# A change to a kernel

A Trainium2 kernel in raw Bass. Each change is traced through the code before it is run; then its result is given, and at the end why.

## The inputs

From the reference program:

~~~python
D_MODEL = 1024
BATCH = 1
SEQ = 256
DEPTH = 1
MOBA_HEADS = 8
MOBA_HEAD_DIM = 64
MOBA_WIDTH = MOBA_HEADS * MOBA_HEAD_DIM
MOBA_BLOCK = 256
MOBA_TOPK = 3
MOBA_QCHUNK = 16
HGRN_HEADS = 4
HGRN_EXPAND = 128
HGRN_HEAD_DIM = 128
HGRN_WIDTH = HGRN_HEADS * HGRN_EXPAND
HGRN_CHUNK = 64
IN_SIZES = (MOBA_WIDTH, MOBA_WIDTH, MOBA_WIDTH,
            HGRN_WIDTH, HGRN_WIDTH, HGRN_WIDTH, HGRN_WIDTH,
            D_MODEL, D_MODEL)
IN_COLS = sum(IN_SIZES)
PEER_HEADS = 8
PEER_NKEYS = 128
PEER_EXPERTS = PEER_NKEYS * PEER_NKEYS
PEER_KEY_DIM = 128
PEER_HALF = PEER_KEY_DIM // 2
PEER_TOPK = 16
PEER_TOKEN_CHUNK = 512
DEEPNORM_ALPHA = (2.0 * DEPTH) ** 0.25
DEEPNORM_BETA = (8.0 * DEPTH) ** -0.25
LN_EPS = 1e-5
RMS_EPS = 1e-6
kernel_name = "hybrid_moba_hgrn2_peer_deepnorm_adaln"
F32 = jnp.float32
_drawn_inputs = setup_inputs
def setup_inputs(seed: int = 0) -> dict:
    key = jax.random.key(seed)
    ks = jax.random.split(key, 20)
    D, L = D_MODEL, DEPTH
    n = jax.random.normal
    return {
        'x': n(ks[0], (BATCH, SEQ, D), F32),
        'c': n(ks[1], (BATCH, D), F32),
        'w_ada': n(ks[2], (L, D, 6 * D), F32) * (0.5 * D ** -0.5),
        'b_ada': n(ks[3], (L, 6 * D), F32) * 0.01,
        'w_in': n(ks[4], (L, D, IN_COLS), F32) * D ** -0.5,
        'w_branch_a': n(ks[5], (L, MOBA_WIDTH, D), F32) * (MOBA_WIDTH ** -0.5 * DEEPNORM_BETA),
        'w_branch_b': n(ks[6], (L, HGRN_WIDTH, D), F32) * (HGRN_WIDTH ** -0.5 * DEEPNORM_BETA),
        'w_out': n(ks[7], (L, D, D), F32) * (D ** -0.5 * DEEPNORM_BETA),
        'hgrn_lb': 1.0 + 0.1 * n(ks[8], (L + 1, HGRN_WIDTH), F32),
        'hgrn_norm_g': 1.0 + 0.01 * n(ks[9], (L, HGRN_WIDTH), F32),
        'ln1_g': 1.0 + 0.01 * n(ks[10], (L, D), F32),
        'ln1_b': 0.01 * n(ks[11], (L, D), F32),
        'peer_wq': n(ks[12], (L, D, PEER_HEADS * PEER_KEY_DIM), F32) * D ** -0.5,
        'peer_subkeys': n(ks[13], (L, PEER_HEADS, 2, PEER_NKEYS, PEER_HALF), F32) * PEER_HALF ** -0.5,
        'peer_u': n(ks[14], (L, PEER_EXPERTS, D), F32) * D ** -0.5,
        'peer_v': n(ks[15], (L, PEER_EXPERTS, D), F32) * DEEPNORM_BETA,
        'ln2_g': 1.0 + 0.01 * n(ks[16], (L, D), F32),
        'ln2_b': 0.01 * n(ks[17], (L, D), F32),
    }
def setup_inputs(seed=0):
    import zlib
    import numpy as np
    out = dict(_drawn_inputs(seed))
    spreads = {}
    factors = {'b_ada': 5.304,
     'hgrn_lb': 23.841,
     'hgrn_norm_g': 200.0,
     'ln1_g': 66.909,
     'ln1_b': 66.349,
     'ln2_g': 194.414,
     'ln2_b': 188.271,
     'w_branch_a': 2.78}
    for name, (base, spread) in spreads.items():
        noise = np.random.default_rng([zlib.crc32(name.encode()), seed]).standard_normal(out[name].shape)
        drawn = base * np.exp(spread * noise) if base else spread * noise
        out[name] = __import__('jax').numpy.asarray(drawn.astype(out[name].dtype))
    for name, factor in factors.items():
        out[name] = (out[name] * factor).astype(out[name].dtype)
    return out
~~~

## The kernel

This version passes the check below. Parts that the changes do not touch are left out, as marked.

~~~python
from contextlib import ExitStack
import concourse.bass as bass
from concourse import mybir
P = 128
F32 = mybir.dt.float32
F32R = mybir.dt.float32r
U32 = mybir.dt.uint32
I32 = mybir.dt.int32
ALU = mybir.AluOpType
ACT = mybir.ActivationFunctionType
AX = mybir.AxisListType.X
T = 256
TT = T // P
D = 1024
KC = D // P
HEADS = 8
DH = 64
HG = 4
# ... lines 19 to 26 left out
NEG = -3.0e38
# ... lines 28 to 34 left out
FIRST = 6
FW = 256 * FIRST
UP = 2 * (NA - FIRST)
# ... lines 38 to 42 left out
ADA_W, ADA_SLOTS = 1024, 4
ADA_TILES = 3 * KC
CHUNK_SLOTS = 3
# ... lines 46 to 49 left out
def used(b, h=1):
    return 2 * (b - FIRST) + h + 1
def evac_count(b):
    mine = b in DVE_EVAC
    return sum(1 for x in range(b + 1) if (x in DVE_EVAC) == mine)
def ada_at(b):
# ... lines 56 to 62 stand in the diff
    assert first >= ADA_TILES
    return out
def layer(nc, xT_d, x_d, c_d, ada1_d, w_ada_d, b_cols_d, b_ada_d, w1_d, ws_d, lb_d, norm_g_d, ln1_g_d, ln1_b_d, ln1_cols_d,
          keys_d, u_d, v_d, ln2_g_d, ln2_b_d, x1_d, out_d):
    with ExitStack() as ctx:
# ... lines 68 to 70 left out
        def sem(name):
            return ctx.enter_context(nc.semaphore(name))
# ... lines 73 to 77 left out
        SM, AR = 16384, 17408
        small_at = [SM]
        def small(name, n, dt=F32):
            at = small_at[0]
            small_at[0] += -(-n // 8) * 8
            assert small_at[0] <= AR
            return sb(name, at, [n], dt)
        ident = small("ident", P)
        iota = small("iota", P)
        c_col = small("c_col", KC)
        c_sig = small("c_sig", KC)
        sc_col = small("sc_col", KC)
        ones_col = small("ones_col", 1)
        ones_pp = small("ones_pp", P)
        lb_raw = small("lb_raw", 2 * HG)
        lb_max = small("lb_max", HG)
        lb_e = small("lb_e", 2 * HG)
        lb_col = small("lb_col", HG)
        om_lb = small("om_lb", HG)
        mod1 = small("mod1", 2 * KC)
        b_cols = small("b_cols", 2 * KC)
        mod2 = small("mod2", 2 * KC)
        decay = small("decay", HG * NCH)
        rmax = small("rmax", 2 * TT)
        rsum = small("rsum", 2 * TT)
        rinv = small("rinv", 2 * TT)
# ... lines 104 to 110 stand in the diff
        mv = small("mv", TT * 2)
        std = small("std", TT)
        rstd = small("rstd", TT)
        shift1 = small("shift1", 1)
        shift = small("shift", 1)
        gsum = small("gsum", TT * PH)
        ginv = small("ginv", TT * PH)
        raw1 = [sb(f"raw1_{s}", AR + 11264 + FW * s, [FW]) for s in range(CHUNK_SLOTS)]
        hi1 = [sb(f"hi1_{s}", AR + 3072 + FW * s, [FW], F32R) for s in range(2)]
        lo1 = [sb(f"lo1_{s}", AR + (6144, 32768)[s], [FW], F32R) for s in range(2)]
        ada1 = [sb(f"ada1_{s}", AR + (0, 8192, 19456)[s], [KC, 2 * P]) for s in range(CHUNK_SLOTS)]
        part = [sb(f"part{s}", AR + 31232 + 512 * s, [2, 2 * P]) for s in range(2)]
# ... lines 123 to 142 left out
        xT = sb("xT", AR + 17408, [KC, T])
        sig_a = sb("sig_a", AR + 17408, [KC, T])
        sig_b = sb("sig_b", AR + 19456, [KC, T])
        ada = sb("ada", AR + 21504, [ADA_SLOTS, ADA_W])
        acc = sb("acc", AR + 25600, [2, 2 * ADA_W])
# ... lines 148 to 155 left out
        gt1 = sb("gt1", AR + 10240, [D])
# ... lines 157 to 184 left out
        x1_b = sb("x1_b", E0, [TT, D])
        gt2_b = sb("gt2_b", E0 + 2048, [D])
        ln2_g = sb("ln2_g", E0 + 3072, [D])
        ln2_b = sb("ln2_b", E0 + 4096, [D])
        z2 = sb("z2", E0 + 5120, [TT, D])
        ln1_g = sb("ln1_g", E0 + 7168, [D])
        ln1_b = sb("ln1_b", E0 + 8192, [D])
        ada2 = [sb(f"ada2_{s}", AR + 12288 + 1024 * s, [D]) for s in range(2)]
        gt2_acc = [sb(f"gt2_acc{s}", AR + 10240 + 1024 * s, [D]) for s in range(2)]
# ... lines 194 to 197 left out
        px = [bank("px0"), bank("px1"), bank("px2"), bank("px3")]
        p1 = [pw[1], pv[0], pv[1], px[1], px[2], px[3]]
        def acc_bank(b):
            return p1[b] if b < FIRST else pw[b % 2]
        iota_p = pv[0][:, 0:P]
        top_b = pv[0][:, P:P + TOPK]
        top_f = pv[0][:, P + TOPK:P + 3 * TOPK].rearrange("p (a k) -> p a k", a=2)
        pos2 = pv[0][:, P + 3 * TOPK:P + 5 * TOPK].bitcast(U32).rearrange("p (a k) -> p a k", a=2)
        raw_landed = [sem(f"raw_landed{s}") for s in range(RING)]
# ... lines 207 to 215 stand in the diff
        hi1_ready, lo1_ready, part_ready, mod1_done, h_hi_ready, h_lo_ready, chunk_used, first_done = (sem(s) for s in (
            "hi1_ready", "lo1_ready", "part_ready", "mod1_done", "h_hi_ready", "h_lo_ready", "chunk_used", "first_done"))
        sum_chain, b_cols_ready, mod1_copied = sem("sum_chain"), sem("b_cols_ready"), sem("mod1_copied")
        ada2_landed = [sem(f"ada2_landed{s}") for s in range(2)]
        gt2_summed, gt2_bias_landed, gt2_done, gt2_added = (sem(s) for s in (
# ... lines 221 to 229 stand in the diff
        f_ready, lf_ready, d_ready, e_ready, qk_ready = (sem(s) for s in (
            "f_ready", "lf_ready", "d_ready", "e_ready", "qk_ready"))
        aT_done, aT_copied, aT_ready = sem("aT_done"), sem("aT_copied"), sem("aT_ready")
        kl_done, kl_ready = sem("kl_done"), sem("kl_ready")
        ds_done, state_ready = sem("ds_done"), sem("state_ready")
        o_done, o_copied, ss_ready, rms_ready, yb_ready, ybT_done = (sem(s) for s in (
# ... lines 236 to 241 stand in the diff
        x_landed, keys_cleared, keys_landed = sem("x_landed"), sem("keys_cleared"), sem("keys_landed")
        var_ready, std_ready, x1_ready, x1T_done, h2f_ready = (sem(s) for s in (
# ... lines 244 to 269 left out
        def _(sp):
            def load_piece(m):
                if m >= RING:
                    sp.wait_ge(lo_ready, m - RING + 1)
                sp.dma_start(raw[:, m % RING], piece_src(m)).then_inc(raw_landed[m % RING], 16)
            def load_block(b):
                load_piece(2 * (b - FIRST))
                load_piece(2 * (b - FIRST) + 1)
            def load_ada1(c):
# ... lines 279 to 297 stand in the diff
                    sp.wait_ge(ada_done, t - ADA_SLOTS + 1)
# ... lines 299 to 319 stand in the diff
            for b in range(FIRST + 2, NA):
                load_block(b)
                for t in ada_at(b):
                    load_ada(t)
                if b == BRANCH + 2:
# ... lines 325 to 330 stand in the diff
                        q = slice(half * DH, (half + 1) * DH)
                        sp.dma_start(keys[q, :, half * NK:(half + 1) * NK], keys_d[q]).then_inc(keys_landed, 16)
            for m in range(UP, VP + NK):
                load_piece(m)
                r = m - VP
                if GT2_LOAD <= r < GT2_LOAD + 4 * KC and (r - GT2_LOAD) % 4 == 0:
                    k = (r - GT2_LOAD) // 4
                    if k == 0:
                        sp.wait_ge(piece_used, VP + GT2_ROW)
                    if k >= 2:
                        sp.wait_ge(gt2_summed, k - 1)
                    sp.dma_start(ada2[k % 2][:, :], w_ada_d[k * P:(k + 1) * P, 3 * D:4 * D]).then_inc(ada2_landed[k % 2], 16)
            for half in range(2):
                q = slice(half * 512, (half + 1) * 512)
                sp.wait_ge(z2_ready, half + 1)
                sp.dma_start(out_d[P:2 * P, q], z2[:, 1, q]).then_inc(out_done, 16)
            sp.wait_ge(out_done, 32)
        @block.gpsimd
        def _(pool):
            n = [0]
            def link(ins):
                n[0] += 1
                ins.then_inc(pool_chain, 1)
                pool.wait_ge(pool_chain, n[0])
            def split_lo(m):
                pool.wait_ge(hi_ready, m + 1)
                nc.gpsimd.tensor_tensor(w_lo[:, m % RING], raw[:, m % RING], w_hi[:, m % RING].bitcast(F32), ALU.subtract) \
                    .then_inc(lo_ready, 1)
            nc.gpsimd.memset(ones_pp[:, :], 1.0)
# ... lines 360 to 370 left out
            link(nc.gpsimd.iota(iota[:, :].bitcast(I32), pattern=[[1, P]], base=0, channel_multiplier=0))
            nc.gpsimd.tensor_copy(iota[:, :], iota[:, :].bitcast(I32)).then_inc(consts, 1)
# ... lines 373 to 380 stand in the diff
                                    compare_op=ALU.is_ge, fill=0.0, base=0,
                                    pattern=[[0, TT * HG], [1, P]], channel_multiplier=-1).then_inc(aT_ready, 1)
# ... lines 383 to 389 left out
            for m in range(UP, VP):
                split_lo(m)
# ... lines 392 to 394 left out
            pool.dma_start(ln1_g[:, :], ln1_g_d.partition_broadcast(P)).then_inc(x1_back, 16)
            pool.dma_start(ln1_b[:, :], ln1_b_d.partition_broadcast(P)).then_inc(x1_back, 16)
            pool.dma_start(gt2_b[:, :], b_ada_d[0:1, 5 * D:6 * D].rearrange("a n -> (a n)").partition_broadcast(P)) \
                .then_inc(gt2_bias_landed, 16)
            pool.dma_start(ln2_g[:, :], ln2_g_d.partition_broadcast(P)).then_inc(end_landed, 16)
            pool.dma_start(ln2_b[:, :], ln2_b_d.partition_broadcast(P)).then_inc(end_landed, 16)
            pool.wait_ge(end_landed, 32)
            for half in range(2):
                q = slice(half * 512, (half + 1) * 512)
# ... lines 404 to 406 left out
                nc.gpsimd.tensor_tensor(z2[:, 0, q], z2[:, 0, q], ln2_b[:, q], ALU.add).then_inc(z2_scaled, 1)
# ... lines 408 to 411 left out
        def _(act):
            def copy(out, in_, **kw):
                return nc.scalar.activation(out, in_, ACT.Copy, **kw)
            def split_hi(m):
                act.wait_ge(raw_landed[m % RING], 16 * (m // RING + 1))
                if m >= RING:
                    act.wait_ge(piece_used, m - RING + 1)
                copy(w_hi[:, m % RING], raw[:, m % RING]).then_inc(hi_ready, 1)
# ... lines 420 to 438 stand in the diff
                last.then_inc(mod1_copied, 1)
                act.wait_ge(mod1_copied, c + 1)
                for out in (a_hi, xT):
                    last = nc.scalar.activation(out[:, c], xT[:, c], ACT.Identity, scale=mod1[:, 2 * c + 1:2 * c + 2],
                                                bias=mod1[:, 2 * c:2 * c + 1])
# ... lines 444 to 449 stand in the diff
            split_block(FIRST)
            split_block(FIRST + 1)
            for e in range(FIRST):
# ... lines 453 to 455 left out
                if e < HQ:
                    nc.scalar.activation(lf[:, r * 512:(r + 1) * 512], src[:, :], ACT.Sigmoid).then_inc(act_took, 1)
                elif e < HI:
                    nc.scalar.activation(qh[:, r * 512:(r + 1) * 512], src[:, :], ACT.Sigmoid).then_inc(sig_done, 1)
                else:
                    copy(vh[:, :, r * 256:(r + 1) * 256], src[:, :].rearrange("p (a n) -> p a n", a=TT)).then_inc(act_took, 1)
            for b in range(FIRST + 2, NA):
# ... lines 463 to 467 left out
                if VA <= e < VA + 2:
                    r = e - VA
                    copy(va[:, :, r * 256:(r + 1) * 256], pw[s][:, :].rearrange("p (a n) -> p a n", a=TT)).then_inc(act_took, 1)
                if HGATE <= e < HGATE + 2:
                    r = e - HGATE
                    nc.scalar.activation(sgh[:, :, r * 256:(r + 1) * 256], pw[s][:, :].rearrange("p (a n) -> p a n", a=TT),
                                         ACT.Sigmoid).then_inc(sig_done, 1)
                for lo, dst, scale in ((QA, qT, DH ** -0.5), (KA, kT, 1.0)):
                    if lo <= e < lo + 2:
                        r = e - lo
                        copy(dst[:, 2 * r:2 * r + 2], pw[s][:, :].rearrange("p (c t) -> p c t", c=2), scale=scale) \
                            .then_inc(act_took, 1)
                for lo, dst in ((GA, sig_a), (GB, sig_b)):
                    if lo <= e < lo + 4:
                        r = e - lo
                        copy(dst[:, 2 * r:2 * r + 2], pw[s][:, :].rearrange("p (c t) -> p c t", c=2)).then_inc(act_took, 1)
# ... lines 484 to 486 left out
                if b == 9:
                    act.wait_ge(d_ready, 2)
                    nc.scalar.activation(k_e[:, :], q_e[:, :], ACT.Exp, scale=-1.0).then_inc(act_chain, 1)
# ... lines 490 to 505 left out
                if b == 15:
                    for t, src in enumerate((pv[1], px[3])):
                        act.wait_ge(kl_done, t + 1)
                        copy(kl_nat[:, t], src[:, :].rearrange("p (h t) -> p h t", h=HG)).then_inc(kl_ready, 1)
                if b == 19:
                    for t, src in enumerate((px[3], pv[0])):
                        act.wait_ge(o_done, t + 1)
                        copy(o_nat[:, t], src[:, :]).then_inc(o_copied, 1)
# ... lines 514 to 523 left out
                if 0 <= h < HEADS:
# ... lines 525 to 527 left out
                    copy(pT[:, :], px[1][:, 0:3 * P]).then_inc(pT_ready, 1)
# ... lines 529 to 531 left out
                for h in range(1, HEADS, 2):
                    if b == h + 15:
                        act.wait_ge(pv_done, h + 1)
                        copy(yaT[:, h // 2], px[2][:, 0:T]).then_inc(ya_copied, 1)
# ... lines 536 to 540 left out
                if b == 22:
                    act.wait_ge(ya_copied, HEADS // 2)
                    copy(y_hi[:, 0:4], yaT[:, :, :]).then_inc(act_hi, 1)
# ... lines 544 to 548 left out
                if BRANCH <= e < BRANCH + 4:
                    r = e - BRANCH
                    act.wait_ge(mix_ready, r + 1)
                    copy(m_hi[:, 2 * r:2 * r + 2], mix[:, :].rearrange("p (c t) -> p c t", c=2)).then_inc(m_hi_ready, 1)
# ... lines 553 to 555 left out
                if e == WOUT + 3:
# ... lines 557 to 564 left out
                    def h2_hi(t, half):
                        q = slice(half * 4, half * 4 + 4)
                        copy(a_hi[:, q, t * P:(t + 1) * P], h2f[:, q, t * P:(t + 1) * P]).then_inc(h2_hi_ready, 1)
# ... lines 568 to 621 left out
            def split_w(v):
                if v >= RING:
                    act.wait_ge(piece_used, VP + v - RING + 1)
                copy(ws_hi[:, v % RING], W[:, v]).then_inc(wsplit_hi, 1)
# ... lines 626 to 649 left out
            for t in range(TT):
                act.wait_ge(var2_ready, t + 1)
                nc.scalar.activation(std[:, t:t + 1], std[:, t:t + 1], ACT.Sqrt).then_inc(std2_ready, 1)
                if t == 0:
                    act.wait_ge(shift_ready, 1)
                    for half in range(2):
                        nc.scalar.activation(z2[:, 0, half * 512:(half + 1) * 512], px[half][:, :], ACT.Identity,
                                             scale=rstd[:, 0:1], bias=shift[:, :]).then_inc(zn_ready, 1)
        @block.tensor
        def _(pe):
# ... lines 660 to 690 left out
            def rows_block(b, x_hi, x_lo):
                for t, bk in enumerate((pw[b % 2], pv[b % 2])):
                    q = slice(t * P, (t + 1) * P)
                    for h in range(2):
                        hi, lo = (w.rearrange("p (k c) -> p k c", k=KC // 2) for w in weights(2 * (b - FIRST) + h))
# ... lines 696 to 709 left out
            def mod1(c):
                pe.wait_ge(part_ready, c + 1)
                for s in range(2):
                    for i in range(2):
                        last = nc.tensor.matmul(px[0][:, 2 * c + s:2 * c + s + 1], part[c % 2][:, i, s * P:(s + 1) * P],
                                                ones_col[:, :], start=i == 0, stop=i == 1)
                last.then_inc(mod1_done, 1)
            def first_block(b, c):
                hi, lo = (w[c % 2][:, 256 * b:256 * (b + 1)] for w in (hi1, lo1))
                for s in range(2):
                    q = slice(s * P, (s + 1) * P)
                    pair = (a_hi[:, c, q], a_lo[:, c, q], hi, lo) if b in NATURAL else (hi[:, q], lo[:, q], a_hi[:, c], a_lo[:, c])
                    last = three(p1[b][:, s * T:(s + 1) * T], [pair], start=c == 0 and s == 0, stop=c == KC - 1 and s == 1)
                if c == KC - 1:
# ... lines 724 to 736 stand in the diff
            def after(b):
                if b == 12:
                    pe.wait_ge(qk_ready, 2)
                    pe.wait_ge(act_took, evac_count(HI + 1))
                    for t, dst in enumerate((px[3], pv[0])):
                        for h in range(HG):
                            q = slice(h * T + t * P, h * T + (t + 1) * P)
                            last = nc.tensor.matmul(dst[:, h * P:(h + 1) * P], k_e[:, q], q_e[:, q], start=True, stop=True)
                        last.then_inc(aT_done, 1)
                if b == 13:
                    for t, dst in enumerate((pv[1], px[3])):
                        if t:
                            pe.wait_ge(aT_copied, 1)
                        for h in range(HG):
                            q = slice(h * T + t * P, h * T + (t + 1) * P)
                            last = nc.tensor.transpose(dst[:, h * P:(h + 1) * P], k_l[:, q], ident[:, :])
                        last.then_inc(kl_done, 1)
                if b in (14, 15):
                    for n in ((0,) if b == 14 else (1, 2)):
# ... lines 756 to 760 left out
                        t, q = n // 2, slice((n % 2) * CH, (n % 2 + 1) * CH)
# ... lines 762 to 765 left out
                if b == 17:
                    pe.wait_ge(aT_ready, 1)
                    pe.wait_ge(state_ready, 3)
                    for t, dst in enumerate((px[3], pv[0])):
                        for h in range(HG):
                            o = slice(h * P, (h + 1) * P)
                            for c in range(2):
                                n, r = 2 * t + c, slice(c * CH, (c + 1) * CH)
# ... lines 774 to 778 left out
                        last.then_inc(o_done, 1)
# ... lines 780 to 813 left out
                if b == WOUT - 1:
                    pe.wait_ge(ada_done, ADA_TILES)
# ... lines 816 to 926 left out
            for v in range(NK - RING):
# ... lines 928 to 931 left out
                if v == GT2_ADD:
                    pe.wait_ge(gt2_summed, KC)
                    for half in range(2):
                        for s in range(2):
                            last = nc.tensor.matmul(pw[half][:, :], ones_pp[:, :], gt2_acc[s][:, half * 512:(half + 1) * 512],
# ... lines 937 to 946 left out
        def _(dve):
            v = nc.vector
            chain = {"n": 0, "at": None}
            def link(ins):
                chain["n"] += 1
                ins.then_inc(dve_chain, 1)
                dve.wait_ge(dve_chain, chain["n"] if chain["at"] is None else chain["at"] + chain["n"])
            def mark(ins, s, value):
                ins.then_inc(s, 1)
                dve.wait_ge(s, value)
            def split_lo(m):
                dve.wait_ge(hi_ready, m + 1)
# ... lines 959 to 999 stand in the diff
            dve.wait_ge(lb_e_ready, 1)
# ... lines 1001 to 1015 stand in the diff
                    x = h % 2
                    dve.wait_ge(s_done, h + 1)
# ... lines 1018 to 1021 left out
                    link(v.scalar_tensor_tensor(prob[:, x], dist[:, :], -(2.0 ** (-8.0 * (h + 1) / HEADS)), px[0][:, 0:3 * P],
                                                ALU.mult, ALU.add))
                    v.reduce_max(rmax[:, 2 * x:2 * x + 1], prob[:, x, 0:P], AX)
                    link(v.reduce_max(rmax[:, 2 * x + 1:2 * x + 2], prob[:, x, P:3 * P], AX))
                    mark(v.tensor_scalar(rmax[:, 2 * x:2 * x + 2], rmax[:, 2 * x:2 * x + 2], -1.0, None, ALU.mult), s_max, h + 1)
                if b != WQ + 1:
                    split_lo(2 * (b - FIRST))
                    if not BRANCH <= b - 2 < BRANCH + 4:
                        split_lo(2 * (b - FIRST) + 1)
                e = b - 2
                s = e % 2
                if b == FIRST + 1:
                    for r in range(2):
                        q = slice(r * 512, (r + 1) * 512)
# ... lines 1036 to 1042 left out
                if b == FIRST + 1:
                    dve.wait_ge(act_took, evac_count(HF + 1))
                    dve.wait_ge(first_done, FIRST)
                    for c in range(HG):
                        q = slice(c * T, (c + 1) * T)
                        last = v.tensor_scalar(lf[:, q], lf[:, q], om_lb[:, c:c + 1], lb_col[:, c:c + 1], ALU.mult, ALU.add)
                    link(last)
                    v.tensor_scalar(kh[:, :], lf[:, :], -1.0, 1.0, ALU.mult, ALU.add).then_inc(f_ready, 1)
                if b == 8:
# ... lines 1052 to 1056 left out
                    v.tensor_tensor(q_e[:, :].rearrange("p (n c) -> p n c", c=CH), bc,
                                    bc[:, :, CH // 2:CH // 2 + 1].broadcast_to(full), ALU.subtract).then_inc(d_ready, 1)
                    v.tensor_tensor(k_l[:, :].rearrange("p (n c) -> p n c", c=CH),
                                    bc[:, :, CH - 1:CH].broadcast_to(full), bc, ALU.subtract).then_inc(d_ready, 1)
# ... lines 1061 to 1078 left out
                if b == 19:
# ... lines 1080 to 1085 left out
                    v.tensor_scalar(sumsq[:, :], sumsq[:, :], 1.0 / P, RMS_EPS, ALU.mult, ALU.add).then_inc(ss_ready, 1)
# ... lines 1087 to 1094 left out
                if b == 19:
                    dve.wait_ge(rms_ready, 1)
                    link(v.reciprocal(rms_i[:, :], rms[:, :]))
                    dve.wait_ge(norm_landed, 16)
# ... lines 1099 to 1104 left out
                if b == 21:
                    dve.wait_ge(act_hi, 1)
                    for t, src in enumerate((pv[1], px[3])):
                        q = slice(t * P, (t + 1) * P)
                        last = v.tensor_tensor(y_lo[:, 4:8, q], src[:, :].rearrange("p (h t) -> p h t", h=HG),
                                               y_hi[:, 4:8, q].bitcast(F32), ALU.subtract)
                    last.then_inc(act_lo, 1)
                if b == 22:
                    dve.wait_ge(act_hi, 2)
                    v.tensor_tensor(y_lo[:, 0:4], yaT[:, :, :], y_hi[:, 0:4].bitcast(F32), ALU.subtract).then_inc(act_lo, 1)
                if BRANCH <= e < BRANCH + 4:
                    r = e - BRANCH
                    q = slice(2 * r, 2 * r + 2)
                    dve.wait_ge(gates_ready, 1)
                    dve.wait_ge(piece_used, used(e))
                    if r >= 1:
                        dve.wait_ge(m_hi_ready, r)
                    v.tensor_tensor(br_a[:, :], pw[s][:, :], sig_a[:, q].rearrange("p c t -> p (c t)"), ALU.mult)
# ... lines 1123 to 1136 stand in the diff
                    dve.wait_ge(piece_used, used(e))
                    if r == 0:
                        dve.wait_ge(x_landed, 32)
                    ins = v.tensor_tensor(x1[:, :, q], pw[s][:, :].rearrange("p (a n) -> p a n", a=TT),
                                          gt1[:, q].unsqueeze(1).broadcast_to([P, TT, 256]), ALU.mult)
                    mark(ins, dve_took, evac_count(e))
                    for t in range(TT):
                        last = v.scalar_tensor_tensor(x1[:, t, q], x_nat[:, t, q], ALPHA, x1[:, t, q], ALU.mult, ALU.add)
                    link(last)
                    for t in range(TT):
# ... lines 1147 to 1154 stand in the diff
                if e == WQ - 1:
                    q = slice(3 * 256, 4 * 256)
                    def tile(t):
                        dve.wait_ge(tile0_done if t == 0 else piece_used, 1 if t == 0 else used(e))
                        ins = v.tensor_tensor(x1[:, t, q], (pw, pv)[t][s][:, 0:256], gt1[:, q], ALU.mult)
                        if t:
                            mark(ins, dve_took, evac_count(e))
                        else:
                            link(ins)
                        link(v.scalar_tensor_tensor(x1[:, t, q], x_nat[:, t, q], ALPHA, x1[:, t, q], ALU.mult, ALU.add))
                        link(v.bn_stats(bn[:, (4 * t + 3) * 6:(4 * t + 4) * 6], x1[:, t, q]))
                        link(v.bn_aggr(mv[:, 2 * t:2 * t + 2], bn[:, 24 * t:24 * t + 24]))
                        v.tensor_scalar(std[:, t:t + 1], mv[:, 2 * t + 1:2 * t + 2], LN_EPS, None, ALU.add).then_inc(var_ready, 1)
# ... lines 1168 to 1170 left out
                    def h2_lo(t, half):
                        k = slice(half * 4, half * 4 + 4)
                        dve.wait_ge(h2_hi_ready, 2 * t + half + 1)
                        v.tensor_tensor(a_lo[:, k, t * P:(t + 1) * P], h2f[:, k, t * P:(t + 1) * P],
                                        a_hi[:, k, t * P:(t + 1) * P].bitcast(F32), ALU.subtract).then_inc(h2_lo_ready, 1)
# ... lines 1176 to 1180 left out
                    for half in range(2):
                        n = slice(half * 512, (half + 1) * 512)
                        v.tensor_scalar(x1[:, 1, n], x1[:, 1, n], mv[:, 2:3], rstd[:, 1:2], ALU.subtract, ALU.mult) \
# ... lines 1184 to 1187 left out
                    for k in range(4):
                        ins = v.tensor_scalar(h2f[:, k, P:T], px[2][:, k * P:(k + 1) * P],
                                              mod2[:, KC + k:KC + k + 1], mod2[:, k:k + 1], ALU.mult, ALU.add)
                    ins.then_inc(h2f_ready, 1)
# ... lines 1192 to 1198 left out
            def go(ins):
                chain["n"] += 1
                ins.then_inc(dve_chain, 1)
# ... lines 1202 to 1204 left out
            def topk(i):
# ... lines 1206 to 1211 left out
                for a in range(2):
                    need(first[a])
                    v.max_index(top_i[:, a, 0:8], top_v[:, a, 0:8], s[a])
                    ins = v.match_replace(s_cut[:, a], top_v[:, a, 0:8], s[a], NEG)
                    if a == 0:
                        cut.append(go(ins))
                    else:
                        ins.then_inc(score_used, 1)
# ... lines 1220 to 1301 left out
            def split_w(r):
# ... lines 1303 to 1305 left out
                v.tensor_tensor(ws_lo[:, r % RING], W[:, r], ws_hi[:, r % RING].bitcast(F32), ALU.subtract).then_inc(wsplit_lo, 1)
# ... lines 1307 to 1328 left out
            for r in range(RING, NK):
                split_lo(VP + r)
                split_w(r)
                if GT2_SUM <= r < GT2_SUM + 4 * KC and (r - GT2_SUM) % 4 == 0:
# ... lines 1333 to 1335 left out
                    if k < 2:
                        ins = v.tensor_scalar(a[:, :], ada2[k % 2][:, :], sc_col[:, k:k + 1], None, ALU.mult)
                    else:
                        dve.wait_ge(gt2_summed, k - 1)
                        ins = v.scalar_tensor_tensor(a[:, :], ada2[k % 2][:, :], sc_col[:, k:k + 1], a[:, :], ALU.mult, ALU.add)
                    ins.then_inc(gt2_summed, 1)
                if r == GT2_ADD + 4:
                    dve.wait_ge(gt2_done, 1)
                    dve.wait_ge(gt2_bias_landed, 16)
                    for half in range(2):
                        q = slice(half * 512, (half + 1) * 512)
                        ins = v.tensor_tensor(gt2_b[:, q], pw[half][:, :], gt2_b[:, q], ALU.add)
                    ins.then_inc(gt2_added, 1)
# ... lines 1349 to 1365 left out
            def deviation(t):
                link(v.bn_aggr(mv[:, 2 * t:2 * t + 2], bn[:, 12 * t:12 * t + 12]))
                v.tensor_scalar(std[:, t:t + 1], mv[:, 2 * t + 1:2 * t + 2], LN_EPS, None, ALU.add).then_inc(var2_ready, 1)
# ... lines 1369 to 1377 left out
            for half in range(2):
                y, q = px[2 + half], slice(half * 512, (half + 1) * 512)
                link(v.scalar_tensor_tensor(y[:, :], y[:, :], mv[:, 2:3], ln2_g[:, q], ALU.subtract, ALU.mult))
                v.scalar_tensor_tensor(z2[:, 1, q], y[:, :], rstd[:, 1:2], ln2_b[:, q], ALU.mult, ALU.add).then_inc(z2_ready, 1)
def kernel(**inputs):
    import numpy as np
    import concourse.bacc as bacc
    from concourse.bass_utils import run_bass_kernel_spmd
    a = {k: np.asarray(x) for k, x in inputs.items()}
    def columns(w):
        n = w.shape[1] // 256
        return w.reshape(KC, P, n, 2, P).transpose(2, 1, 3, 0, 4).reshape(n, P, 2048)
    def rows(w):
        n = w.shape[1] // 256
        return w.reshape(KC, P, n, 256).transpose(2, 1, 0, 3).reshape(n, P, 2048)
    w_in = a["w_in"][0]
    cuts = np.cumsum([512] * 7 + [1024])
    qa, ka, va, hq, hf, hi, hg, ga, gb = np.split(w_in, cuts, axis=1)
    br = [a[k][0].reshape(HG, P, 4, 256).transpose(2, 1, 0, 3).reshape(4, P, 1, 1024) for k in ("w_branch_a", "w_branch_b")]
    w1 = np.concatenate([hf, hq, hi], axis=1).reshape(KC, P, FW)
    ada1 = a["w_ada"][0][:, 0:2 * D].reshape(KC, P, 2, KC, P).transpose(3, 1, 0, 2, 4).reshape(KC, P, KC, 2 * P)
    ws = np.concatenate([columns(qa), columns(ka), rows(va), rows(hg),
                         columns(ga), columns(gb), np.concatenate(br, axis=2).reshape(4, P, 2048),
                         rows(a["w_out"][0]), columns(a["peer_wq"][0])])
    u = a["peer_u"][0].reshape(P, NG, 2, KC, P).transpose(1, 4, 2, 3, 0).reshape(NG, P, 2048)
    v = a["peer_v"][0].reshape(P, NG, 2 * D).transpose(1, 0, 2)
    arrays = {
        "xT": a["x"][0].T, "x": a["x"][0], "c": a["c"][0].reshape(KC, P).T, "ada1": ada1, "w_ada": a["w_ada"][0][:, 2 * D:],
# ... lines 1406 to 1412 stand in the diff
    arrays = {"in_" + k: np.ascontiguousarray(x) for k, x in arrays.items()}
    nc = bacc.Bacc("TRN2", target_bir_lowering=False, num_devices=1)
    args = [nc.dram_tensor(k, x.shape, mybir.dt.from_np(x.dtype), kind="ExternalInput").ap() for k, x in arrays.items()]
    args.append(nc.dram_tensor("x1_spill", (T, D), F32).ap())
    args.append(nc.dram_tensor("out_0", (T, D), F32, kind="ExternalOutput").ap())
    layer(nc, *args)
    r = run_bass_kernel_spmd(nc, [arrays], core_ids=[0])
    return r.results[0]["out_0"].reshape(1, T, D)
~~~

## The check

Each version is built for the chip and then run in the instruction-level simulator with its race detector on. The run must end, and the outputs must be finite and agree with the reference within bounds. A version can fail by a data race, a semaphore race, a deadlock, NaN or inf, wrong values, a read of memory that it has not written, or a refusal by the build. The simulator fills memory that was never written with NaN and refuses most reads of bytes that still belong to an earlier tile. The race detector takes semaphore waits and drains, with what follows from them, as order. Queue order serves between TensorE's matmuls and transposes, except in the row-tile case below; on another engine it does not order a compute instruction's write after an earlier compute instruction's read, whatever the distance. It also counts as data races, when nothing orders them, two engines on one PSUM bank and 32-partition quadrant, reads included; two matmuls from different row tiles of one tiling mode into one bank and quadrant; and two Pool instructions in which different Q7 cores both read or both write the same 16 partitions, the cores being counted from each operand's start partition. A wait on an engine's compute instruction covers its earlier compute instructions. Most reads of SBUF or PSUM bytes last written under another tensor's name are refused, padding included.

## Change 1, to the kernel above

~~~diff
--- before.py
+++ after.py
@@ -56,7 +56,7 @@
     first = 0
     out = []
     for x in range(FIRST, BRANCH + 3):
-        n = 0 if x == 19 else 1 if x % 3 else 2
+        n = 0 if x < 9 or x == 19 else 1 if x in (10, 11, 13, 20, 21, 22) else 2
         if x == b:
             out = list(range(first, min(first + n, ADA_TILES)))
         first += n
@@ -104,7 +104,7 @@
         sumsq = small("sumsq", TT * HG)
         rms = small("rms", TT * HG)
         rms_i = small("rms_i", TT * HG)
-        ln_cols = small("ln_cols", 2 * KC)
+        ln_cols = small("ln_cols", 4 * KC)
         sb_cols = small("sb_cols", KC)
         warm = small("warm", 1)
         bn = small("bn", TT * 4 * 6)
@@ -207,9 +207,10 @@
         hi_ready, lo_ready = sem("hi_ready"), sem("lo_ready")
         piece_used = sem("piece_used")
         act_took, dve_took = sem("act_took"), sem("dve_took")
-        small_landed, norm_landed = sem("small_landed"), sem("norm_landed")
-        bias_landed = [sem(f"bias_landed{g}") for g in range(2)]
-        x_chunk_landed = [sem(f"x_chunk_landed{i}") for i in range(3)]
+        c_landed, small_landed, norm_landed = sem("c_landed"), sem("small_landed"), sem("norm_landed")
+        ada1_head_landed = sem("ada1_head_landed")
+        x_chunk_landed = [sem(f"x_chunk_landed{c}") for c in range(KC)]
+        raw1_head_landed = sem("raw1_head_landed")
         ada1_landed = [sem(f"ada1_landed{s}") for s in range(CHUNK_SLOTS)]
         ada1_end_landed = sem("ada1_end_landed")
         raw1_landed = [sem(f"raw1_landed{s}") for s in range(CHUNK_SLOTS)]
@@ -221,9 +222,9 @@
             "gt2_summed", "gt2_bias_landed", "gt2_done", "gt2_added"))
         ada_landed = [sem(f"ada_landed{s}") for s in range(ADA_SLOTS)]
         ada_done = sem("ada_done")
-        acc_cleared = sem("acc_cleared")
         consts = sem("consts")
         pool_chain, dve_chain, act_chain = sem("pool_chain"), sem("dve_chain"), sem("act_chain")
+        lb_landed, prod_ready = sem("lb_landed"), sem("prod_ready")
         lb_e_ready, c_sig_ready, lb_max_ready = sem("lb_e_ready"), sem("c_sig_ready"), sem("lb_max_ready")
         act_hi, act_lo = sem("act_hi"), sem("act_lo")
         sig_done = sem("sig_done")
@@ -236,6 +237,7 @@
             "o_done", "o_copied", "ss_ready", "rms_ready", "yb_ready", "ybT_done"))
         s_done, s_max, p_exp, p_ready, pT_done, pT_ready, pv_done, ya_copied = (sem(s) for s in (
             "s_done", "s_max", "p_exp", "p_ready", "pT_done", "pT_ready", "pv_done", "ya_copied"))
+        gt1_bias_landed = sem("gt1_bias_landed")
         gt1_done, mod2_done, gt1_ready = sem("gt1_done"), sem("mod2_done"), sem("gt1_ready")
         gates_ready, mix_ready, m_hi_ready, m_lo_ready = (sem(s) for s in (
             "gates_ready", "mix_ready", "m_hi_ready", "m_lo_ready"))
@@ -279,19 +281,18 @@
                 s = c % CHUNK_SLOTS
                 if c >= CHUNK_SLOTS:
                     sp.wait_ge(part_ready, c - CHUNK_SLOTS + 1)
-                if c < KC - 1:
+                if 0 < c < KC - 1:
                     sp.dma_start(ada1[s][:, :, :], ada1_d[c]).then_inc(ada1_landed[s], 16)
                 else:
                     sp.dma_start(ada1[s][:, 0:4], ada1_d[c][:, 0:4]).then_inc(ada1_landed[s], 16)
-                    sp.dma_start(ada1[s][:, 4:8], ada1_d[c][:, 4:8]).then_inc(ada1_end_landed, 16)
+                    sp.dma_start(ada1[s][:, 4:8], ada1_d[c][:, 4:8]).then_inc(ada1_end_landed if c else ada1_head_landed, 16)
             def load_raw1(c):
                 s = c % CHUNK_SLOTS
                 if c >= CHUNK_SLOTS:
                     sp.wait_ge(lo1_ready, c - CHUNK_SLOTS + 1)
                 sp.dma_start(raw1[s][:, :], w1_d[c]).then_inc(raw1_landed[s], 16)
-            def load_x(i):
-                q = (slice(0, 1), slice(1, 4), slice(4, 8))[i]
-                sp.dma_start(xT[:, q], xT_d.rearrange("(k p) t -> p k t", p=P)[:, q]).then_inc(x_chunk_landed[i], 16)
+            def load_x(c):
+                sp.dma_start(xT[:, c], xT_d[c * P:(c + 1) * P]).then_inc(x_chunk_landed[c], 16)
             def load_ada(t):
                 third, k, half = ada_tile(t)
                 if t >= ADA_SLOTS:
@@ -299,21 +300,17 @@
                 col = half * ADA_W
                 sp.dma_start(ada[:, t % ADA_SLOTS], w_ada_d[k * P:(k + 1) * P, col:col + ADA_W]) \
                     .then_inc(ada_landed[t % ADA_SLOTS], 16)
-            def load_bias(g):
-                sp.wait_ge(acc_cleared, g + 1)
-                sp.dma_start(acc[0:1, g], b_ada_d[0:1, (g + 1) * 2 * ADA_W:(g + 2) * 2 * ADA_W]).then_inc(bias_landed[g], 16)
-            sp.dma_start(c_col[:, :], c_d).then_inc(small_landed, 16)
-            sp.dma_start(lb_raw[:, :], lb_d).then_inc(small_landed, 16)
-            sp.dma_start(b_cols[:, :], b_cols_d).then_inc(small_landed, 16)
-            for c in range(KC):
+            sp.dma_start(c_col[:, :], c_d).then_inc(c_landed, 16)
+            load_ada1(0)
+            sp.dma_start(raw1[0][:, 0:FW // 2], w1_d[0][:, 0:FW // 2]).then_inc(raw1_landed[0], 16)
+            load_x(0)
+            sp.dma_start(raw1[0][:, FW // 2:FW], w1_d[0][:, FW // 2:FW]).then_inc(raw1_head_landed, 16)
+            for c in range(1, KC):
                 load_ada1(c)
-                if c < 3:
-                    load_x(c)
+                load_x(c)
                 load_raw1(c)
             load_block(FIRST)
             load_block(FIRST + 1)
-            for g in range(2):
-                load_bias(g)
             for t in ada_at(FIRST) + ada_at(FIRST + 1):
                 load_ada(t)
             sp.dma_start(norm_g[:, :], norm_g_d.partition_broadcast(P)).then_inc(norm_landed, 16)
@@ -325,6 +322,9 @@
                     sp.wait_ge(pv_done, HEADS)
                     sp.dma_start(x_nat[:, :, :], x_d.rearrange("(a p) n -> p a n", p=P)).then_inc(x_landed, 16)
                     sp.dma_start(ln_cols[:, :], ln1_cols_d).then_inc(x_landed, 16)
+                    sp.wait_ge(o_done, TT)
+                    sp.dma_start(gt1[:, :], b_ada_d[0:1, 2 * D:3 * D].rearrange("a n -> (a n)").partition_broadcast(P)) \
+                        .then_inc(gt1_bias_landed, 16)
                 if b == WQ:
                     sp.wait_ge(keys_cleared, 1)
                     for half in range(2):
@@ -373,8 +373,6 @@
             link(nc.gpsimd.memset(scan_m[:, :], 1.0))
             nc.gpsimd.memset(scan_m[:, :].rearrange("p (n c) -> p n c", c=CH)[:, :, 0:1], 0.0).then_inc(consts, 1)
             nc.gpsimd.memset(aT[:, :, :, :], 0.0).then_inc(consts, 1)
-            for g in range(2):
-                nc.gpsimd.memset(acc[:, g], 0.0).then_inc(acc_cleared, 1)
             pool.wait_ge(aT_copied, TT)
             nc.gpsimd.affine_select(out=aT[:, :, :, :].rearrange("p a h t -> p (a h) t"),
                                     in_=aT[:, :, :, :].rearrange("p a h t -> p (a h) t"),
@@ -420,19 +418,35 @@
             def take_query(r):
                 act.wait_ge(piece_used, used(WQ + r))
                 copy(qpT[:, 2 * r:2 * r + 2], pw[r % 2][:, :].rearrange("p (c t) -> p c t", c=2)).then_inc(act_took, 1)
+            act.dma_start(lb_raw[:, :], lb_d).then_inc(lb_landed, 16)
+            act.dma_start(b_cols[:, :], b_cols_d).then_inc(small_landed, 16)
+            act.wait_ge(c_landed, 16)
+            nc.scalar.activation(c_sig[:, :], c_col[:, :], ACT.Sigmoid).then_inc(c_sig_ready, 1)
             act.wait_ge(lb_max_ready, 1)
             nc.scalar.activation(lb_e[:, :], lb_e[:, :], ACT.Exp).then_inc(lb_e_ready, 1)
-            act.wait_ge(small_landed, 48)
-            nc.scalar.activation(c_sig[:, :], c_col[:, :], ACT.Sigmoid).then_inc(c_sig_ready, 1)
             def split_hi1(c):
                 act.wait_ge(raw1_landed[c % CHUNK_SLOTS], 16 * (c // CHUNK_SLOTS + 1))
+                if c == 0:
+                    q = slice(0, FW // 2)
+                    copy(hi1[0][:, q], raw1[0][:, q]).then_inc(hi1_ready, 1)
+                    act.wait_ge(raw1_head_landed, 16)
+                    q = slice(FW // 2, FW)
+                    copy(hi1[0][:, q], raw1[0][:, q]).then_inc(hi1_ready, 1)
+                    return
                 if c >= 2:
                     act.wait_ge(chunk_used, c - 1)
                 copy(hi1[c % 2][:, :], raw1[c % CHUNK_SLOTS][:, :]).then_inc(hi1_ready, 1)
+            def products(c):
+                s = c % CHUNK_SLOTS
+                act.wait_ge(ada1_landed[s], 16 * (c // CHUNK_SLOTS + 1))
+                act.wait_ge(mod1_done, c - 1)
+                for k in range(2):
+                    last = nc.scalar.activation(part[c % 2][:, k], ada1[s][:, k], ACT.Identity, scale=sc_col[:, k:k + 1])
+                last.then_inc(prod_ready, 1)
             split_hi1(0)
             act.wait_ge(b_cols_ready, 1)
             for c in range(KC):
-                act.wait_ge(x_chunk_landed[0 if c == 0 else 1 if c < 4 else 2], 16)
+                act.wait_ge(x_chunk_landed[c], 16)
                 act.wait_ge(mod1_done, c + 1)
                 for s in range(2 * c, 2 * c + 2):
                     last = nc.scalar.activation(mod1[:, s:s + 1], px[0][:, s:s + 1], ACT.Identity, bias=b_cols[:, s:s + 1])
@@ -444,6 +458,8 @@
                 last.then_inc(h_hi_ready, 1)
                 if c + 1 < KC:
                     split_hi1(c + 1)
+                if c + 2 < KC:
+                    products(c + 2)
             def split_block(b):
                 split_hi(2 * (b - FIRST))
                 split_hi(2 * (b - FIRST) + 1)
@@ -724,13 +740,15 @@
                     last.then_inc(first_done, 1)
                 return last
             pe.wait_ge(consts, 1)
+            for i in range(20):
+                nc.tensor.matmul(px[3][:, 0:P], ones_pp[:, :], ones_pp[:, :], start=True, stop=True)
             mod1(0)
             for c in range(KC):
                 pe.wait_ge(lo1_ready, c + 1)
                 pe.wait_ge(h_lo_ready, c + 1)
                 for b in range(FIRST):
                     last = first_block(b, c)
-                    if b == 4 and c + 1 < KC:
+                    if b == 2 and c + 1 < KC:
                         mod1(c + 1)
                 if c < KC - 1:
                     last.then_inc(chunk_used, 1)
@@ -959,41 +977,54 @@
                 v.tensor_tensor(w_lo[:, m % RING], raw[:, m % RING], w_hi[:, m % RING].bitcast(F32), ALU.subtract).then_inc(lo_ready, 1)
             def sum_ada(t):
                 third, k, half = ada_tile(t)
-                if t in (0, 2 * KC):
-                    dve.wait_ge(bias_landed[third], 16)
                 dve.wait_ge(ada_landed[t % ADA_SLOTS], 16 * (t // ADA_SLOTS + 1))
                 back = 2 if third == 0 else 1
                 if t >= back:
                     dve.wait_ge(ada_done, t - back + 1)
                 a = acc[:, third, (half % 2) * ADA_W:(half % 2 + 1) * ADA_W]
-                v.scalar_tensor_tensor(a, ada[:, t % ADA_SLOTS], sc_col[:, k:k + 1], a, ALU.mult, ALU.add).then_inc(ada_done, 1)
+                if k == 0:
+                    ins = v.tensor_scalar(a, ada[:, t % ADA_SLOTS], sc_col[:, k:k + 1], None, ALU.mult)
+                else:
+                    ins = v.scalar_tensor_tensor(a, ada[:, t % ADA_SLOTS], sc_col[:, k:k + 1], a, ALU.mult, ALU.add)
+                ins.then_inc(ada_done, 1)
             def split_lo1(c):
-                dve.wait_ge(hi1_ready, c + 1)
+                if c == 0:
+                    for h in range(2):
+                        q = slice(h * FW // 2, (h + 1) * FW // 2)
+                        dve.wait_ge(hi1_ready, h + 1)
+                        ins = v.tensor_tensor(lo1[0][:, q], raw1[0][:, q], hi1[0][:, q].bitcast(F32), ALU.subtract)
+                    ins.then_inc(lo1_ready, 1)
+                    return
+                dve.wait_ge(hi1_ready, c + 2)
                 if c >= 2:
                     dve.wait_ge(chunk_used, c - 1)
                 v.tensor_tensor(lo1[c % 2][:, :], raw1[c % CHUNK_SLOTS][:, :], hi1[c % 2][:, :].bitcast(F32), ALU.subtract) \
                     .then_inc(lo1_ready, 1)
-            def sum_part(c):
+            def sum_part(c, ks):
                 s = c % CHUNK_SLOTS
-                dve.wait_ge(ada1_landed[s], 16 * (c // CHUNK_SLOTS + 1))
-                if c >= 2:
-                    dve.wait_ge(mod1_done, c - 1)
-                for k in range(KC):
-                    if c == KC - 1 and k == 4:
-                        dve.wait_ge(ada1_end_landed, 16)
+                if ks[0] == 0:
+                    dve.wait_ge(ada1_landed[s], 16 * (c // CHUNK_SLOTS + 1))
+                for k in ks:
+                    if c >= 2 and k < 2:
+                        continue
+                    if c in (0, KC - 1) and k == 4:
+                        dve.wait_ge(ada1_end_landed if c else ada1_head_landed, 16)
                     a = part[c % 2][:, k % 2]
                     if k < 2:
                         ins = v.tensor_scalar(a, ada1[s][:, k], sc_col[:, k:k + 1], None, ALU.mult)
                     else:
-                        dve.wait_ge(sum_chain, 6 * c + k - 1)
+                        if c >= 2 and k < 4:
+                            dve.wait_ge(prod_ready, c - 1)
+                        else:
+                            dve.wait_ge(sum_chain, (6 * c if c < 2 else 12 + 4 * (c - 2) - 2) + k - 1)
                         ins = v.scalar_tensor_tensor(a, ada1[s][:, k], sc_col[:, k:k + 1], a, ALU.mult, ALU.add)
-                    if k < KC - 2:
-                        ins.then_inc(sum_chain, 1)
-                ins.then_inc(part_ready, 1)
+                    ins.then_inc(sum_chain if k < KC - 2 else part_ready, 1)
             def h_lo(c):
                 dve.wait_ge(h_hi_ready, c + 1)
                 v.tensor_tensor(a_lo[:, c], xT[:, c], a_hi[:, c].bitcast(F32), ALU.subtract).then_inc(h_lo_ready, 1)
-            dve.wait_ge(small_landed, 48)
+            dve.wait_ge(c_sig_ready, 1)
+            link(v.tensor_tensor(sc_col[:, :], c_col[:, :], c_sig[:, :], ALU.mult))
+            dve.wait_ge(lb_landed, 16)
             link(v.tensor_tensor(lb_max[:, :], lb_raw[:, 0:HG], lb_raw[:, HG:2 * HG], ALU.max))
             mark(v.tensor_tensor(lb_e[:, :].rearrange("p (a h) -> p a h", a=2), lb_raw[:, :].rearrange("p (a h) -> p a h", a=2),
                                  lb_max[:, :].unsqueeze(1).broadcast_to([P, 2, HG]), ALU.subtract), lb_max_ready, 1)
@@ -1001,15 +1032,23 @@
             link(v.tensor_tensor(lb_max[:, :], lb_e[:, 0:HG], lb_e[:, HG:2 * HG], ALU.add))
             link(v.reciprocal(lb_max[:, :], lb_max[:, :]))
             link(v.tensor_tensor(lb_col[:, :], lb_e[:, 0:HG], lb_max[:, :], ALU.mult))
-            link(v.tensor_scalar(om_lb[:, :], lb_col[:, :], -1.0, 1.0, ALU.mult, ALU.add))
-            dve.wait_ge(c_sig_ready, 1)
-            link(v.tensor_tensor(sc_col[:, :], c_col[:, :], c_sig[:, :], ALU.mult))
+            v.tensor_scalar(om_lb[:, :], lb_col[:, :], -1.0, 1.0, ALU.mult, ALU.add)
+            early, late = range(4), range(4, KC)
+            sum_part(0, early)
+            dve.wait_ge(small_landed, 16)
             v.tensor_scalar(b_cols[:, :].rearrange("p (k s) -> p k s", s=2)[:, :, 1],
                             b_cols[:, :].rearrange("p (k s) -> p k s", s=2)[:, :, 1], 1.0, None, ALU.add).then_inc(b_cols_ready, 1)
+            sum_part(0, late)
+            split_lo1(0)
             for c in range(KC):
-                sum_part(c)
-                split_lo1(c)
                 h_lo(c)
+                if c == 0:
+                    sum_part(1, early)
+                if c + 1 < KC:
+                    sum_part(c + 1, late)
+                    split_lo1(c + 1)
+                if c + 2 < KC:
+                    sum_part(c + 2, early)
             for b in range(FIRST, NA):
                 h = b - 13
                 if 0 <= h < HEADS:
@@ -1123,14 +1162,18 @@
                     ins = v.tensor_tensor(br_b[:, :], pv[s][:, :], sig_b[:, q].rearrange("p c t -> p (c t)"), ALU.mult)
                     mark(ins, dve_took, evac_count(e))
                     mark(v.tensor_tensor(mix[:, :], br_a[:, :], br_b[:, :], ALU.add), mix_ready, r + 1)
-                    split_lo(2 * (b - FIRST) + 1)
+                    if r < 3:
+                        split_lo(2 * (b - FIRST) + 1)
                     dve.wait_ge(m_hi_ready, r + 1)
                     mark(v.tensor_tensor(m_lo[:, q].rearrange("p c t -> p (c t)"), mix[:, :],
                                          m_hi[:, q].rearrange("p c t -> p (c t)").bitcast(F32), ALU.subtract), m_lo_ready, r + 1)
+                    if r == 3:
+                        split_lo(2 * (b - FIRST) + 1)
                 if b == WOUT + 1:
                     dve.wait_ge(gt1_done, 1)
-                    v.tensor_copy(gt1[:, 0:512], px[0][:, :])
-                    mark(v.tensor_copy(gt1[:, 512:1024], px[1][:, :]), gt1_ready, 1)
+                    dve.wait_ge(gt1_bias_landed, 16)
+                    v.tensor_tensor(gt1[:, 0:512], px[0][:, :], gt1[:, 0:512], ALU.add)
+                    mark(v.tensor_tensor(gt1[:, 512:1024], px[1][:, :], gt1[:, 512:1024], ALU.add), gt1_ready, 1)
                 if WOUT <= e < WQ - 1:
                     r = e - WOUT
                     q = slice(r * 256, (r + 1) * 256)
@@ -1147,8 +1190,9 @@
                         last = v.bn_stats(bn[:, (4 * t + r) * 6:(4 * t + r + 1) * 6], x1[:, t, q])
                     if r == 1:
                         dve.wait_ge(mod2_done, 1)
-                        v.tensor_copy(mod2[:, 0:KC], px[2][:, 0:KC])
-                        link(v.tensor_scalar(mod2[:, KC:2 * KC], px[2][:, KC:2 * KC], 1.0, None, ALU.add))
+                        v.tensor_tensor(mod2[:, 0:KC], px[2][:, 0:KC], ln_cols[:, 2 * KC:3 * KC], ALU.add)
+                        link(v.scalar_tensor_tensor(mod2[:, KC:2 * KC], px[2][:, KC:2 * KC], 1.0, ln_cols[:, 3 * KC:4 * KC],
+                                                    ALU.add, ALU.add))
                         link(v.tensor_tensor(sb_cols[:, :], ln_cols[:, 0:KC], mod2[:, KC:2 * KC], ALU.mult))
                         v.tensor_tensor(mod2[:, 0:KC], mod2[:, 0:KC], sb_cols[:, :], ALU.add)
                         v.tensor_tensor(mod2[:, KC:2 * KC], mod2[:, KC:2 * KC], ln_cols[:, KC:2 * KC], ALU.mult).then_inc(mod2_ln_ready, 1)
@@ -1406,7 +1450,8 @@
         "b_cols": a["b_ada"][0, 0:2 * D].reshape(2, KC, P).transpose(2, 1, 0).reshape(P, 2 * KC), "b_ada": a["b_ada"],
         "w1": w1, "ws": ws, "lb": a["hgrn_lb"].reshape(2, HG, P).transpose(2, 0, 1).reshape(P, 2 * HG),
         "norm_g": a["hgrn_norm_g"][0], "ln1_g": a["ln1_g"][0], "ln1_b": a["ln1_b"][0],
-        "ln1_cols": np.concatenate([a[k][0].reshape(KC, P).T for k in ("ln1_b", "ln1_g")], axis=1),
+        "ln1_cols": np.concatenate([y.reshape(KC, P).T for y in (a["ln1_b"][0], a["ln1_g"][0], a["b_ada"][0, 3 * D:4 * D],
+                                                                 a["b_ada"][0, 4 * D:5 * D])], axis=1),
         "keys": a["peer_subkeys"][0].transpose(1, 3, 0, 2).reshape(P, PH, NK),
         "u": u, "v": v, "ln2_g": a["ln2_g"][0], "ln2_b": a["ln2_b"][0],
     }
~~~

### Trace

1. The hunks, in order.
 - `ada_at`: new tile counts per block.
 - `ln_cols` grows from 16 to 32 columns.
 - Semaphores: `c_landed`, `ada1_head_landed`, `raw1_head_landed`, `lb_landed`, `prod_ready` and `gt1_bias_landed` are new. `x_chunk_landed` becomes one per chunk. `bias_landed` and `acc_cleared` go.
 - SP: chunk 0 of `ada1` and `raw1` comes in two halves, x per chunk; the bias loads into `acc` go; a broadcast bias load into `gt1` is added.
 - Pool: the `acc` memsets go.
 - ACT: two DMAs, sigmoid moved up, `split_hi1(0)` in halves, and new `products(c)` writing `part[c%2][:, 0:2]`.
 - PE: 20 matmuls into `px[3]`; `mod1(c+1)` after block 2, not 4.
 - DVE: `sum_ada` begins with a multiply at k == 0; `split_lo1`, `sum_part` and the startup order change; one `split_lo` moves for r == 3; gt1 and mod2 add their biases.
 - Host: `ln1_cols` gets two more bias groups.

2. Tile counts. With `w_in` cut as seven 512s and two 1024s, blocks 6 to 21 precede BRANCH = 22, and the loop covers 6 to 24. The new counts from 9 on are 2,1,1,2,1,2,2,2,2,2,0,1,1,1,2,2 = 24. ADA_TILES is 3*8 = 24, so `assert first >= ADA_TILES` holds. Can SP stall? At b = 18 it loads tiles 15 and 16; tile 16 waits for `ada_done` 13, whose last tile, 12, belongs to b = 16. At b = 24 tile 23 waits for 20; tile 19 belongs to b = 22. The need is always two blocks back. The exact place of the `sum_ada` calls on DVE is left out.

3. `acc` without memset. The old `t in (0, 2 * KC)` and `back = 2 if third == 0` show third 0 taking 16 tiles in two interleaved halves, and third 1 taking 8. The body of `ada_tile` is left out, but on that reading k == 0 at t = 0, 1 and 16, each being the first write to its 1024 columns. The biases return through `gt1` (2D:3D) and `ln_cols` (3D:4D and 4D:5D), matching the old rows of `acc`. The arithmetic agrees.

4. `gt1` at AR+10240 is now written by DMA after `pv_done` 8 and `o_done` 2. The tensors sharing those bytes are mostly left out. The DVE reader waits for `gt1_bias_landed` 16.

5. ACT startup. `c_sig` waits for `c_landed` 16. DVE takes `c_sig_ready` before `sc_col`, so `c_col` is covered by the same chain. `lb_raw` is guarded by `lb_landed` 16, `b_cols` by `small_landed` 16. `hi1_ready` now totals 2 for chunk 0 and one per later chunk; `split_lo1(c)` waits for c + 2, so c = 1 waits for 3. The counts match. `lo1_ready` still rises once per chunk, on the second half only.

6. PE warm matmuls. They write `px[3][:, 0:P]` from `ones_pp`, whose memset is Pool's first printed instruction; `pe.wait_ge(consts, 1)` precedes them, though the first increment is in left-out lines. `p1[5]` is `px[3]`, and its first matmul at c == 0, s == 0 has start set. The Trainium skill's PSUM page says such a start clears the bank's written bits, so the leftover ones do not enter the sum.

7. Bank `px[0]`: PE writes columns for `mod1(c+1)` while ACT may read those of c? PE first passes `h_lo_ready` c + 1, which follows `h_hi_ready`, which ACT issues after its `px[0]` read. Ordered.

8. `sum_chain` values. For c = 0, k = 0 to 5 give 1 to 6; k = 2 waits for 1, k = 7 for 6. For c = 1 the totals run 7 to 12. For c = 2, k = 2 and 3 wait for `prod_ready` 1 and give 13 and 14; k = 4 waits for 12 - 2 + 3 = 13, k = 7 for 16, which k = 5 gives. These counts are right.

9. `part_ready`. The old code had `if k < KC - 2: ins.then_inc(sum_chain, 1)` inside the loop, then, one indent further out, `ins.then_inc(part_ready, 1)`, once per chunk on k = 7. The new line is `ins.then_inc(sum_chain if k < KC - 2 else part_ready, 1)` at the indent of the loop body. So k = 6 and k = 7 both increment `part_ready`: two per chunk. Do the waiters count by two? PE's `mod1` is outside every hunk and reads `pe.wait_ge(part_ready, c + 1)`; SP still has `sp.wait_ge(part_ready, c - CHUNK_SLOTS + 1)`. Neither is doubled.

10. By hand, c = 0. DVE k = 6 accumulates into `part[0][:, 0]` and makes `part_ready` 1. DVE k = 7 then reads and writes `part[0][:, 1]` and makes it 2. PE `mod1(0)` waits for 1, met by k = 6, and for i = 1 reads `part[0][:, 1, ...]` as the stationary operand. A wait on k = 6 covers DVE's earlier instructions, not k = 7. Could another wait on PE before that read cover k = 7? Before `mod1(0)` only `consts` 1 is waited for. Nothing orders the write and the read, on any schedule.

11. c = 1. `mod1(1)` waits for 2, which chunk 0's k = 7 gives. PE's other waits by then are `lo1_ready` 1 and `h_lo_ready` 1. DVE runs `sum_part(1, early)` only after `h_lo(0)`, so all of `part[1]` is unordered with the matmuls reading it, and may be unwritten. A middle trip, c = 3, waits for 4, met by chunk 1. SP's reload of `ada1[0]` for c = 3 waits for 1, so it can overwrite `ada1[0][:, 7]` while k = 7 of chunk 0 reads it. `products(c)` waits for `mod1_done` c - 1, which no longer implies the sums of chunk c - 2 ended.

12. Is it a semaphore race instead? All increments of `part_ready` come from DVE in its own order, so the wait for 1 is met by one definite increment, k = 6. The fault is in the data it protects.

13. The `split_lo` for r == 3 (b = 27) now follows `m_hi_ready` 4. Piece 43's low half is for block 27, while block 26 needs m, so no loop shows. `lo_ready` order is kept.

14. Ranking. The `part[0][:, 1]` read against the k = 7 write comes first and is certain. An unwritten read of `part[1]`, NaN or wrong modulation would come later and depend on timing. The forecast is a data race on `part` between DVE and TensorE.

Verdict before the run: it fails with a data race (chance of passing: 3 in 100).

### Result

The version failed with a data race.

~~~text
RaceCondition: Single-core race (core 0)
WRITE(ada1_0_94) without proper synchronization with prior op READ(ada1_0_94) which is DVE instruction #16, but this WRITE is only synchronized with DVE instructions through #15. The current op is SDMA packets on HWDGE queue of SP (qSPDynamicHW) engines 0,1,2,3,4,5,6,7,8,9,10,11,12,13,14,15 (#12 on engine 0).
Prior Instruction I-10614 : DVE TensorScalarPtr wait:S[sum_chain]>=6 out=[dt.float32@part0_97_set+256:[[512, 128], [1, 256]]] in=[dt.float32@ada1_0_94_set+1792:[[2048, 128], [1, 256]], dt.float32@sc_col_58_set+7:[[8, 128], [1, 1]], dt.float32@part0_97_set+256:[[512, 128], [1, 256]]] op0=AluOpType.mult reverse0=False op1=AluOpType.add reverse1=False apply_transpose=False is_tensor_scalar_addr=False is_scalar_tensor_tensor=True is_tensor_tensor_scan=False negate_second_output=False  update:S[part_ready]++1
Current Instruction I-186 :  SP DMACopy wait:S[part_ready]>=1 out=[dt.float32@ada1_0_94_set:[[2048, 128], [1, 2048]]] in=[dt.float32@in_ada1_set+786432:[[2048, 128], [1, 2048]]] queue=qSPDynamicHW mode=Copy oob_is_err=True cce_op=AluOpType.bypass single_packet=False ant_dge_precooked=True  update:S[ada1_landed0]+=16
~~~

## Trying a fix

Steps 9 and 11 found this fault. DVE #16, with `sum_chain` 6 and `ada1_0` offset 1792, is k = 7 of chunk 0; SP's chunk-3 load, at `part_ready` 1, is ordered only through #15, k = 6. The repair must signal `part_ready` on k = 7 alone.

~~~diff
--- before.py
+++ after.py
@@ -1019,5 +1019,8 @@
                             dve.wait_ge(sum_chain, (6 * c if c < 2 else 12 + 4 * (c - 2) - 2) + k - 1)
                         ins = v.scalar_tensor_tensor(a, ada1[s][:, k], sc_col[:, k:k + 1], a, ALU.mult, ALU.add)
-                    ins.then_inc(sum_chain if k < KC - 2 else part_ready, 1)
+                    if k < KC - 2:
+                        ins.then_inc(sum_chain, 1)
+                    elif k == KC - 1:
+                        ins.then_inc(part_ready, 1)
             def h_lo(c):
                 dve.wait_ge(h_hi_ready, c + 1)
~~~

Each chunk now raises `part_ready` once, on its last sum, so the `c + 1` wait of `mod1` and SP's reload wait cover every read of `ada1` and both halves of `part`. The `sum_chain` totals stay the same, and no startup wait closes a loop. The remaining risk lies later: the bytes under the `gt1` bias load and the `ada_at` schedule depend partly on left-out lines. A pass is likely. Chance of passing: 86 in 100.

The patched version passed the check.

The run confirms that raising `part_ready` on k = 7 alone clears the reported race and shows none behind it; the patched version was not run on a chip. It proves no other hunk alone. The patch cures the fault and gives up no overlap that was sound: the split sums and `products` stay. Doubling the counts in the waits of SP and of `mod1` would also do, so "must signal `part_ready` on k = 7 alone" is too strong.

## Why change 1 failed

The stated checker rules decide it: a wait on an engine's compute instruction covers that instruction and its earlier compute instructions, not the next. Before the change, `ins.then_inc(part_ready, 1)` stood outside the loop, on each chunk's last instruction.

A chip is likely harmed too (not run): the count drifts, so `mod1(1)` can pass before `sum_part(1, early)` is issued, and the load for c = 4 may replace `ada1[1]` before it is summed.

The trace in hindsight. Step 9 decided it. Step 11 named the reported pair: the reload of `ada1[0]` for c = 3 against k = 7 of chunk 0.

Step 2 is false in "The need is always two blocks back": at b = 20, tile 17 waits for `ada_done` 14, whose tile 13 belongs to b = 17, three back. Its conclusion survives, since two is the least.

Step 14 is false in "The `part[0][:, 1]` read against the k = 7 write comes first": the message reports SP's write to `ada1_0`. The TensorE race has the same cause.

The patched version settles steps 4 and 13 under this check. Step 3's tile layout, step 4's neighbours of `gt1` and step 6's first `consts` increment rested on left-out lines. The patched version has none of the races named in steps 10 and 11.

To carry over. When a semaphore increment is folded into a loop or a conditional expression, count its increments per trip and compare them with every unchanged waiter; then, for the compute instructions that each wait must cover, check that the increment meeting it comes from the last of them, from a later compute instruction or drain on the same engine, or from one that waits or drains order behind them.
